# A change to a kernel

A Trainium2 kernel in Tile. Each change is traced through the code before it is run; then its result is given, and at the end why.

## The inputs

From the reference program:

~~~python
D_MODEL = 1024
BATCH = 1
SEQ = 512
DEPTH = 2
N_MIXERS = 2
RMS_EPS = 1e-6
GM_CHUNK = 128
GM_WIDTH = 2 * D_MODEL
GM_GROUPS = 8
GM_GROUP_DIM = GM_WIDTH // GM_GROUPS
RET_QK_DIM = 256
RET_HEADS = D_MODEL // RET_QK_DIM
RET_V_DIM = 2 * D_MODEL // RET_HEADS
RET_CHUNK = 128
ROPE_BASE = 10000.0
D_FF = 4 * D_MODEL
N_A = (DEPTH + 1) // 2
N_B = DEPTH // 2
kernel_name = "hybrid_gmlp_retention_trunk"
_drawn_inputs = setup_inputs
def setup_inputs(seed: int = 0) -> dict:
    key = jax.random.key(seed)
    ks = jax.random.split(key, 16)
    f32 = jnp.float32
    nrm = lambda k, shape, scale: jax.random.normal(k, shape, f32) * scale
    return {
        "x": nrm(ks[0], (BATCH, SEQ, D_MODEL), 1.0),
        "norm_mix_g": 1.0 + nrm(ks[1], (DEPTH, D_MODEL), 0.02),
        "norm_ffn_g": 1.0 + nrm(ks[2], (DEPTH, D_MODEL), 0.02),
        "a_w_in": nrm(ks[3], (N_A, D_MODEL, 2 * GM_WIDTH), D_MODEL ** -0.5),
        "a_b_in": nrm(ks[4], (N_A, 2 * GM_WIDTH), 0.02),
        "a_v_norm_g": 1.0 + nrm(ks[5], (N_A, GM_WIDTH), 0.02),
        "a_w_s": nrm(ks[6], (N_A, GM_GROUPS, GM_CHUNK, GM_CHUNK), GM_CHUNK ** -0.5),
        "a_b_s": 1.0 + nrm(ks[7], (N_A, GM_GROUPS, GM_CHUNK), 0.02),
        "a_w_out": nrm(ks[8], (N_A, GM_WIDTH, D_MODEL), GM_WIDTH ** -0.5),
        "b_w_in": nrm(ks[9], (N_B, D_MODEL, 2 * RET_HEADS * (RET_QK_DIM + RET_V_DIM)), D_MODEL ** -0.5),
        "b_head_norm_g": 1.0 + nrm(ks[10], (N_B, RET_HEADS * RET_V_DIM), 0.02),
        "b_w_out": nrm(ks[11], (N_B, RET_HEADS * RET_V_DIM, D_MODEL), (RET_HEADS * RET_V_DIM) ** -0.5),
        "mlp_w1": nrm(ks[12], (DEPTH, D_MODEL, D_FF), D_MODEL ** -0.5),
        "mlp_w2": nrm(ks[13], (DEPTH, D_FF, D_MODEL), D_FF ** -0.5),
        "final_norm_g": 1.0 + nrm(ks[14], (D_MODEL,), 0.02),
    }
def setup_inputs(seed=0):
    import zlib
    import numpy as np
    out = dict(_drawn_inputs(seed))
    spreads = {}
    factors = {'a_b_in': 2.947,
     'a_v_norm_g': 16.573,
     'a_b_s': 18.127,
     'b_head_norm_g': 147.601,
     'final_norm_g': 23.462,
     'norm_ffn_g': 4.578}
    for name, (base, spread) in spreads.items():
        noise = np.random.default_rng([zlib.crc32(name.encode()), seed]).standard_normal(out[name].shape)
        drawn = base * np.exp(spread * noise) if base else spread * noise
        out[name] = __import__('jax').numpy.asarray(drawn.astype(out[name].dtype))
    for name, factor in factors.items():
        out[name] = (out[name] * factor).astype(out[name].dtype)
    return out
~~~

## The kernel

This version passes the check below. Parts that the changes do not touch are left out, as marked.

~~~python
from contextlib import ExitStack
import numpy as np
import concourse.bass as bass
import concourse.tile as tile
from concourse import mybir
from concourse.masks import make_identity
from concourse._compat import with_exitstack
F32 = mybir.dt.float32
F32R = mybir.dt.float32r
I32 = mybir.dt.int32
AF = mybir.ActivationFunctionType
ALU = mybir.AluOpType
PSUM = bass.MemoryType.PSUM
P = 128
T = 512
D = 1024
KD = D // P
NT = T // P
FF = 4096
GW = 2048
H = 4
DK = 256
DV = 512
EPS = 1e-6
class Raw:
    def __init__(self, src, parts=1, adds=(), over=None):
        self.src, self.parts, self.tile, self.done = src, parts, None, 0
        self.adds, self.over, self.next, self.slot, self.split, self.uses = adds, over, None, None, 0, 0
        self.extra = True
        if over is not None:
            over.next = self
    def free(self):
        return self.split >= self.uses and (self.next is None or self.next.free())
class Piece:
    def __init__(self, raw, view, shape, raws=(), make=None, over=None):
        self.raws, self.view, self.shape = [raw, *raws], view, shape
        self.make, self.over = make, over
        self.src = self.hi = self.lo = None
def pieces_f(w, rows, cols):
    out = []
    for c in range(cols[0], cols[1], 256):
        raw = Raw(w[rows[0] : rows[1], c : c + 256].rearrange("(k p) n -> p k n", p=P))
        for i in range(2):
            out.append(Piece(raw, (slice(None), slice(None), slice(i * P, (i + 1) * P)), [P, 8, P]))
    return out
def pieces_t(w, rows, cols, parts=1):
    out = []
    for r in range(rows[0], rows[1], 512):
        raw = Raw(w[r : r + 512, cols[0] : cols[1]].rearrange("(k p) n -> p k n", p=P), parts)
        for i in range(2):
            out.append(Piece(raw, (slice(None), slice(2 * i, 2 * i + 2), slice(None)), [P, 2, 512]))
    return out
def pieces_o(w, rows, cols):
    out = []
    for c in range(cols[0], cols[1], 512):
        raw = Raw(w[rows[0] : rows[1], c : c + 512].rearrange("(k p) n -> p k n", p=P))
        for i in range(2):
            out.append(Piece(raw, (slice(None), slice(None), slice(i * 256, (i + 1) * 256)), [P, 4, 256]))
    return out
@with_exitstack
def trunk(ctx, tc, x, norm_mix_g, norm_ffn_g, a_w_in, a_b_in, a_v_norm_g, a_w_s, a_b_s, a_w_out,
          b_w_in, b_head_norm_g, b_w_out, mlp_w1, mlp_w2, final_norm_g, trig, decay, out):
    nc = tc.nc
    ctx.enter_context(tc.manual_schedule())
    keep = ctx.enter_context(tc.tile_pool(name="keep", bufs=1))
    wts = ctx.enter_context(tc.tile_pool(name="wts", bufs=3))
    bigp = ctx.enter_context(tc.tile_pool(name="bigp", bufs=17))
    work = ctx.enter_context(tc.tile_pool(name="work", bufs=2))
    psum = ctx.enter_context(tc.tile_pool(name="psum", bufs=6, space=PSUM))
    LOOK = 3
    extra = []
    def big(shape, dt, name):
        return bigp.tile(shape, dt, tag="big", name=name)
    def tmp(name, tag, bufs=2):
        return work.tile([P, T], F32, tag=tag, name=name, bufs=bufs)
    def zt(name):
        return tmp(name, "z", 4)
    def acc(name):
        return psum.tile([P, 512], F32, tag="acc", name=name, bufs=6)
    def mis(name):
        return psum.tile([P, 512], F32, tag="mis", name=name, bufs=2)
    def f32(ap):
        return ap.bitcast(F32)
    ident = keep.tile([P, P], F32, name="ident")
    onesr = keep.tile([P, P], F32R, name="onesr")
    rows = keep.tile([P, P], F32, name="rows")
    rows2 = keep.tile([16, P], F32, name="rows2")
    gT = keep.tile([P, 80], F32, name="gT")
    wide = keep.tile([P, D], F32, name="wide")
    rbc, r2bc = wide[:, 0:T], wide[:, T:D]
    r4 = keep.tile([P, NT], F32, name="r4")
    ssqv = keep.tile([P, NT, 4], F32, name="ssqv")
    rs4 = keep.tile([P, NT], F32, name="rs4")
    ssf = keep.tile([P, NT, 2], F32, name="ssf")
    ms0 = keep.tile([P, NT], F32, name="ms0")
    mhalf = keep.tile([P, 2 * NT], F32, name="mhalf")
# ... lines 97 to 103 stand in the diff
    make_identity(nc, ident)
    nc.gpsimd.memset(rows, 1.0)
    nc.gpsimd.memset(mhalf, -0.5)
    nc.gpsimd.memset(mone, -1.0)
    nc.gpsimd.tensor_tensor(out=two, in0=ident[:, 0:64], in1=ident[:, 64:P], op=ALU.add)
    vecs = [
        norm_mix_g.rearrange("l (k p) -> (l k) p", p=P),
        norm_ffn_g.rearrange("l (k p) -> (l k) p", p=P),
        a_v_norm_g.rearrange("l (k p) -> (l k) p", p=P),
        b_head_norm_g.rearrange("l (k p) -> (l k) p", p=P),
        a_b_in[0:1, 0:GW].rearrange("l (k p) -> (l k) p", p=P),
    ]
    nc.scalar.dma_start(out=rows2, in_=vecs[0])
    nc.scalar.activation(ssqv[:, 0, :], mhalf[:, 0:NT], AF.Gelu_apprx_tanh)
    nc.scalar.copy(out=onesr, in_=rows)
    MIX, FFN, VG, HG, BU = 0, 16, 32, 48, 64
    order, steps, raws, pending = [], [], [], []
    may, hold = {"extra": True}, []
    pos = {"raw": 0, "piece": 0, "low": 0, "done": 0}
    def load_part(r):
        s = r.src.shape[1] // r.parts
        i = r.done
        nc.sync.dma_start(out=r.tile[:, i * s : (i + 1) * s, :], in_=r.src[:, i * s : (i + 1) * s, :])
        r.done += 1
    def place(r):
        a, shape, name = raws.index(r), [P] + list(r.src.shape[1:]), f"raw{raws.index(r)}"
        if r.next is not None:
            return big(shape, F32, name)
        used = [x.slot for x in raws[:a] if x.slot is not None and not x.free()]
        if used.count("own") < 2:
            r.slot = "own"
            return wts.tile(shape, F32, tag="raw", name=name, bufs=2)
        for i, t in enumerate(extra if r.extra else ()):
            if i not in used:
                r.slot = i
                return t.rearrange("p (a b) -> p a b", a=shape[1])
        return None
    def load_raws():
        while pos["raw"] < len(raws):
            r = raws[pos["raw"]]
            if r.over is not None:
                if r.over.split < r.over.uses:
                    return
                r.tile, r.done = r.over.tile, r.parts
            elif r.tile is None:
                t = place(r)
                if t is None:
                    return
                r.tile = t
            while r.done < r.parts:
                load_part(r)
            if hold is not None:
                hold.append(r)
            else:
                add_up(r)
            pos["raw"] += 1
    def add_up(r):
        for src in r.adds:
            nc.gpsimd.dma_start(out=r.tile, in_=src, accum_op=ALU.add)
    def release():
        nonlocal hold
        held, hold = hold, None
        for r in held:
            add_up(r)
    def prep_tiles(i):
        p = order[i]
        p.hi = wts.tile(p.shape, F32R, tag="wH", name=f"wH{i}", bufs=4)
        p.lo = wts.tile(p.shape, F32R, tag="wL", name=f"wL{i}", bufs=3)
    def prep(upto, low=None):
        low = upto if low is None else low
        while pos["piece"] < min(upto, len(order)):
            p = order[pos["piece"]]
# ... lines 176 to 194 left out
    def launch(g):
        if next(g, "end") != "end":
            pending.append(g)
    def advance():
        for g in list(pending):
            if next(g, "end") == "end":
                pending.remove(g)
# ... lines 202 to 217 left out
    def do(fn):
        step(lambda: fn())
    def mm3(ps, ah, al, bh, bl, start, stop, resumed=False):
        for i, (a, b) in enumerate(((ah, bh), (ah, bl), (al, bh))):
            nc.tensor.matmul(ps, lhsT=a, rhs=b, start=start and i == 0, stop=stop and i == 2, skip_group_check=resumed)
    state = {}
# ... lines 224 to 236 left out
    def squares(k, gcol):
# ... lines 238 to 240 left out
        else:
            sq = tmp(f"sq{gcol}_{k}", "sq")
            nc.scalar.activation(sq, xT[k], AF.Square)
            nc.gpsimd.tensor_tensor(out=state["ssq"], in0=state["ssq"], in1=sq, op=ALU.add)
    def rsqrt(dst, a, n):
        nc.gpsimd.tensor_tensor(out=dst, in0=a, in1=mhalf[:, 0:n], op=ALU.pow)
# ... lines 247 to 251 left out
    def split(src, name, low=nc.vector):
        tag = "uz" if src.shape[1] == T else "small"
        hi, lo = [work.tile(list(src.shape), F32R, tag=tag, name=f"{name}_{i}", bufs=2) for i in range(2)]
        nc.scalar.copy(out=hi, in_=src)
        low.tensor_tensor(out=lo, in0=src, in1=f32(hi), op=ALU.subtract)
        return hi, lo
    def stats(ssq, dst, scale, name, power=mhalf):
        hi, lo = split(ssq, f"st_{name}", nc.gpsimd)
        yield
        ps = mis(f"st_{name}")
        nc.tensor.matmul(ps, lhsT=onesr, rhs=hi, start=True, stop=False)
        nc.tensor.matmul(ps, lhsT=onesr, rhs=lo, start=False, stop=True)
        own = tmp(f"own_{name}", "uz")
        a = work.tile([P, NT], F32, tag="ms", name=f"ms_{name}", bufs=2)
# ... lines 266 to 272 left out
    def wide_stats(ssq, dst, scale, name):
        hi, lo = split(ssq, f"st_{name}", nc.gpsimd)
        yield
        ps = mis(f"st_{name}")
        nc.tensor.matmul(ps, lhsT=onesr, rhs=hi, start=True, stop=False)
        nc.tensor.matmul(ps, lhsT=onesr, rhs=lo, start=False, stop=True)
        own = tmp(f"own_{name}", "uz")
        a, r = [work.tile([P, 8], F32, tag=t, name=f"{t}_{name}", bufs=1) for t in ("wa", "wr")]
        mask = two.unsqueeze(1).broadcast_to([P, 8, 64])
        nc.vector.tensor_tensor(out=by_half(own), in0=by_half(ps), in1=mask, op=ALU.mult)
        nc.vector.tensor_reduce(out=a, in_=by_half(own), op=ALU.add, axis=mybir.AxisListType.X)
        nc.vector.tensor_scalar(out=a, in0=a, scalar1=scale, scalar2=EPS, op0=ALU.mult, op1=ALU.add)
        rsqrt(r, a, 8)
        yield
        part = work.tile([P, 8], F32R, tag="wp", name=f"wp_{name}", bufs=1)
        nc.scalar.copy(out=part, in_=r)
        nc.vector.tensor_sub(out=part[64:P, :], in0=r[64:P, :], in1=f32(part[64:P, :]))
        dg = work.tile([P, T], F32R, tag="uz", name=f"dg_{name}", bufs=2)
        nc.vector.tensor_tensor(out=by_half(dg), in0=mask, in1=f32(part).unsqueeze(2).broadcast_to([P, 8, 64]), op=ALU.mult)
        yield
        ps = mis(f"bc_{name}")
        nc.tensor.matmul(ps, lhsT=onesr, rhs=dg, start=True, stop=True)
        nc.scalar.copy(out=dst, in_=ps)
# ... lines 296 to 302 left out
        ps = mis(f"bc_{name}")
        nc.tensor.matmul(ps, lhsT=onesr, rhs=d[0], start=True, stop=False)
        nc.tensor.matmul(ps, lhsT=onesr, rhs=d[1], start=False, stop=True)
        nc.scalar.copy(out=dst, in_=ps)
# ... lines 307 to 322 left out
    def feat(p, bufs, evac, name, behind=None, bank=acc, first=False):
        def run(p):
            ps = bank(name)
            mm_f(p, ps, *bufs(), range(8), 7)
            advance()
            refill()
            if first:
                launch(evac(ps))
            if behind:
                behind()
            if not first:
                launch(evac(ps))
        step(run, p)
    def feat_late(p, q, bufs, evacs, name, cut, behind=None):
        def run(p, q):
# ... lines 338 to 344 left out
            if behind:
                behind()
            launch(evacs[0](pa))
            launch(evacs[1](pb))
        step(run, p, q)
    def tokens(plist, bufs, evac, name, behind=None, last=None, banks=(acc,) * 4):
        accs = {}
        behind = behind or {}
        def one(i):
            def run(p):
                if i == 0:
                    for n in range(NT):
                        accs[n] = banks[n](f"{name}_{n}")
                aH, aL = bufs()
                for n in range(NT):
                    s = slice(n * P, (n + 1) * P)
                    for k in range(2):
                        kk = 2 * i + k
                        mm3(accs[n], aH[kk][:, s], aL[kk][:, s], p.hi[:, k, :], p.lo[:, k, :], kk == 0, kk == 7)
                advance()
                refill()
                if i in behind:
                    behind[i]()
                if i == 3:
                    for n in range(NT):
                        launch(evac(n, accs[n]))
            return run
        for i, p in enumerate(plist[:2] if last else plist):
            step(one(i), p)
        if last:
            step(lambda *ps: last(bufs, accs, evac, *ps), *plist[2:])
# ... lines 376 to 384 stand in the diff
        t4 = Raw(part(1, 0), adds=[part(1, 0)], over=t2)
        wraws = [Raw(part(0, 0)), t1, Raw(part(1, 0)), t2, Raw(part(1, 1)), Raw(part(0, 1), adds=[part(1, 1)]), t4]
        pl = [[Piece(r, (slice(None), slice(2 * i, 2 * i + 2), slice(None)), [P, 2, 512]) for i in range(2)] for r in wraws]
        parts, banks = {}, {}
        BANK = "acbacda" if apart else "acbacaa"
        FIRST = (0, 1, 2, 5) if apart else (0, 1, 2)
        OUT = [[((0, 0), ALU.add)], [((1, 1), ALU.add)], [((0, 0), ALU.add)], [((0, 1), ALU.subtract)], [((0, 1), ALU.add)],
               [((1, 1), ALU.subtract)], [((1, 0), ALU.add)]]
# ... lines 393 to 401 stand in the diff
        def one(s, i):
            then = dict(zip(plan, plan[1:])).get(s)
            def run(p):
                bk = BANK[s]
                if i == 0 and s in FIRST:
                    banks[bk] = [acc(f"sm{name}{bk}{t}") for t in range(2)]
                for t in range(2):
                    for k in range(2):
                        kk = 2 * i + k
                        mm3(banks[bk][t], *parts[s](kk, t), p.hi[:, k, :], p.lo[:, k, :], s in FIRST and kk == 0, kk == 3, True)
                advance()
                refill()
                if i == 0 and then is not None:
                    form(then)
                if (s, i) in behind:
                    behind[s, i]()
# ... lines 418 to 429 stand in the diff
        def ending(p, q):
            (m, n), op = OUT[plan[-1]][0]
            for t in range(2):
                bk = banks[BANK[plan[-1]]][t]
# ... lines 434 to 441 stand in the diff
                parts[s] = a(s)
        turns = [lambda s=s: [step(one(s, i), pl[s][i]) for i in range(2)] for s in plan]
        if last:
            turns[-1] = lambda: step(ending, *pl[plan[-1]])
        return t1, form, turns
    lo_t, hi_t = slice(0, T // 2), slice(T // 2, T)
    def half(v):
        return v.rearrange("p (k t) -> p k t", t=T // 2)
    def side_split(sp):
        return lambda k, t: tuple(sp[:, j, k, t * P : (t + 1) * P] for j in range(2))
    def side_acts(b, name):
        sums = {}
        def block(h, ts, c):
            return aF[b + h][:, 2 * c : 2 * c + 2, ts]
        def src(s, c):
            if s in (0, 2, 6):
                return block(*((0, lo_t), None, (1, lo_t), None, None, None, (1, hi_t))[s], c)
            if s == 1:
                sums["s", c] = half(tmp(f"sa{name}{c}", "uz"))
                nc.vector.tensor_sub(out=sums["s", c], in0=block(0, hi_t, c), in1=block(1, hi_t, c))
            elif s == 3:
                nc.vector.tensor_sub(out=sums["s", c], in0=sums["s", c], in1=block(0, lo_t, c))
            elif s == 4:
                nc.vector.tensor_add(out=sums["s", c], in0=sums["s", c], in1=block(1, lo_t, c))
            else:
                sums["d", c] = half(tmp(f"sd{name}{c}", "sq"))
                nc.vector.tensor_sub(out=sums["d", c], in0=block(0, lo_t, c), in1=block(0, hi_t, c))
                return sums["d", c]
            return sums["s", c]
        def make(s):
            sp = big([P, 2, 4, T // 2], F32R, f"sp{name}{s}")
            vs = []
            for c in range(2):
                vs.append(src(s, c))
                nc.scalar.copy(out=sp[:, 0, 2 * c : 2 * c + 2, :], in_=vs[c])
            for c in range(2):
                hi, lo = (sp[:, j, 2 * c : 2 * c + 2, :] for j in range(2))
                nc.vector.tensor_sub(out=lo, in0=vs[c], in1=f32(hi))
            return side_split(sp)
        return make
    def side_h(gcol, name):
        sums = {}
        def g(k):
            return gT[:, gcol + k : gcol + k + 1]
        def scaled(c, k0, ts):
# ... lines 487 to 495 left out
        def make(s):
            if s in (0, 2, 6):
                k0, t0 = ((0, 0), None, (4, 0), None, None, None, (4, 2))[s]
# ... lines 499 to 502 left out
            vs = []
# ... lines 504 to 517 left out
            for c in range(2):
                hi, lo = (sp[:, j, 2 * c : 2 * c + 2, :] for j in range(2))
# ... lines 520 to 526 left out
    v_raw, gu, yH, yL, bx = {}, {}, {}, {}, {}
# ... lines 528 to 541 left out
        ps = mis(f"g_t{lo}")
# ... lines 543 to 545 left out
        ps = (mis, acc)[k // 2 % 2](f"xt{k}")
# ... lines 547 to 569 left out
    def evac_v(j):
        def ev(n, ps):
            if n == 0:
                v_raw[j] = big([P, NT, 512], F32, f"v{j}")
            z, v = zt(f"vz{j}_{n}"), v_raw[j][:, n, :]
            nc.vector.scalar_tensor_tensor(out=z, in0=ps, scalar=r4[:, n : n + 1], in1=bx[j], op0=ALU.mult, op1=ALU.add)
            nc.scalar.activation(v, z, AF.Gelu_apprx_tanh)
            for _ in range(2 + n if j == 0 else 0):
                yield
            nc.scalar.activation(z, v, AF.Square, accum_out=ssqv[:, n, j : j + 1])
# ... lines 580 to 587 left out
        s = work.tile([P, NT], F32, tag="ms", name="ssv", bufs=2)
# ... lines 589 to 597 left out
    def evac_u(f):
        def ev(ps):
            j, c = f // 4, f % 4
            if c == 0:
                gu[j] = big([P, 4, T], F32, f"gu{j}")
            while "rbc" not in state:
                yield
            z = zt(f"uz{f}")
            nc.vector.tensor_mul(z, ps, rbc)
            nc.scalar.activation(gu[j][:, c, :], z, AF.Gelu_apprx_tanh, bias=gT[:, BU + f : BU + f + 1])
        return ev
    def gate(f):
        j, c, g = f // 4, f % 4, f // 2
        ps = mis(f"sg{f}")
        for n in range(NT):
            nc.tensor.matmul(ps[:, n * P : (n + 1) * P], lhsT=v_raw[j][:, n, c * P : (c + 1) * P], rhs=bx["ws"][:, 1, g, :], start=True, stop=True)
        def gen():
            if c == 0:
                yH[j] = big([P, 4, T], F32R, f"yH{j}")
                yL[j] = big([P, 4, T], F32R, f"yL{j}")
            s = zt(f"sg{f}")
            nc.vector.scalar_tensor_tensor(
                out=s.rearrange("p (n t) -> p n t", t=P),
                in0=ps.rearrange("p (n t) -> p n t", t=P),
                scalar=gT[:, VG + f : VG + f + 1],
                in1=bx["bs"][:, g : g + 1, :].broadcast_to([P, NT, P]),
                op0=ALU.mult,
                op1=ALU.add,
            )
            nc.gpsimd.tensor_tensor(out=s, in0=s, in1=gu[j][:, c, :], op=ALU.mult)
            yield
            nc.scalar.copy(out=yH[j][:, c, :], in_=s)
            yield
            nc.vector.tensor_sub(out=yL[j][:, c, :], in0=s, in1=f32(yH[j][:, c, :]))
        launch(gen())
    def evac_x(gcol=None, scaled=False):
        def ev(i, ps):
            if scaled:
                t = tmp(f"xs{i}", "uz")
                nc.vector.tensor_mul(t, ps, r2bc)
                nc.vector.tensor_add(xT[i], xT[i], t)
            else:
                nc.vector.tensor_add(xT[i], xT[i], ps)
            if gcol is not None:
                norm_chunk(i, gcol)
        return ev
    def out_piece(p, i, h, name, gcol=None, between=None, behind=None, act=None, bank=acc, scaled=False):
        ev = evac_x(gcol, scaled)
        hi, lo = act or (yH, yL)
        def run(p):
            for t in range(2):
                ps = bank(f"{name}{h}_{i}{t}")
                mm_o(p, t, ps, hi[h], lo[h])
                if t == 1:
                    advance()
                    refill()
                    if behind:
                        behind()
                elif between:
                    between()
                ev(2 * i + t, ps)
        step(run, p)
    def nxt(g, times=1):
        return lambda: [next(g, None) for _ in range(times)]
# ... lines 662 to 721 left out
        fresh.update((n, m) for n in range(2) for m in range(2))
# ... lines 723 to 739 left out
    for what in "puupupuupupupup":
# ... lines 741 to 775 left out
    aH, aL, aF, tok = {}, {}, {}, {}
    def evac_n(l, q, i):
        def ev(ps):
            b = 2 * q + i // 4
            if i % 4 == 0:
                aF[b] = big([P, 4, T], F32, f"aF{l}{q}_{i}")
            a = aF[b][:, i % 4, :]
            if l == 1:
                nc.scalar.activation(a, ps, AF.Relu)
                nc.scalar.activation(a, a, AF.Square)
                return iter(())
            return evac_0(ps, a, i)
# ... lines 788 to 801 left out
    def split_a(l, i):
# ... lines 803 to 806 left out
        h, lo, a = aH[b][:, i % 4, :], aL[b][:, i % 4, :], aF[b][:, i % 4, :]
        nc.scalar.copy(out=h, in_=a)
# ... lines 809 to 811 left out
    def dense(l, hooks):
        pl = pieces_f(mlp_w1[l], (0, D), (0, 1024))
# ... lines 814 to 817 left out
        for q in range(3 if l == 0 else 2):
            pl = pieces_f(mlp_w1[l], (0, D), (1024 * (q + 1), 1024 * (q + 2)))
            _, form, products = seven(mlp_w2[l], 1024 * q, 0, side_acts(2 * q, f"{l}{q}"), tok, f"{l}{q}", (0, 1, 2, 3, 5, 4, 6) if q == 2 else range(7), scaled=l == 1)
            do(lambda f=form: f(0))
            i = j = 0
            for what in "upupupupuupuupp" if q == 2 else "upupupupupupupu":
# ... lines 824 to 828 left out
                else:
                    feat(pl[i], hs, evac_n(l, q + 1, i), f"up{l}{q + 1}_{i}", bank=mis)
                    i += 1
                    if q == 2 and i == 8:
                        do(lambda: [split_a(l, i) for i in range(2)])
        if l == 0:
            do(lambda: extra.clear())
    def got_rbc(l, g):
        next(g, None)
        state["rbc", l] = True
    nrm_f0 = norm("ffn0")
    def tok0():
        for c in range(2):
            tok[c] = big([P, NT, 512], F32, f"ytok{c}")
        fresh.update((n, m) for n in range(2) for m in range(2))
    def down_last(gcol, ahead):
        pl = pieces_f(mlp_w2[0], (3072, 4096), (0, D))
        ev = evac_x(gcol)
        def back(i):
            ps = mis(f"yt{i}")
            for n in range(NT):
                nc.tensor.transpose(ps[:, n * P : (n + 1) * P], tok[i // 4][:, n, (i % 4) * P : (i % 4 + 1) * P], ident)
            nc.vector.tensor_add(xT[i], xT[i], ps)
        def evac(i):
            return lambda ps: (ev(i, ps), iter(()))[1]
        feat_late(pl[0], pl[1], last_acts, (evac(0), evac(1)), "dn0", 4, lambda: (back(0), back(1)))
        for i in range(2, 8):
            feat(pl[i], last_acts, evac(i), f"dn0_{i}", lambda i=i: back(i))
            if i in ahead:
                ahead[i]()
    do(tok0)
    dense(0, {2: nxt(nrm_f0), 3: nxt(nrm_f0), 4: nxt(nrm_f0), 5: lambda: got_rbc(0, nrm_f0)})
# ... lines 861 to 892 stand in the diff
            yield
        m = [zt(f"m{h}{which}{i}") for i in range(4)]
        nc.vector.tensor_mul(m[0], pa, cos)
        nc.vector.tensor_mul(m[3], pa, sin)
        nc.vector.tensor_mul(m[1], pb, sin)
        nc.vector.tensor_mul(m[2], pb, cos)
        nc.gpsimd.tensor_tensor(out=m[0], in0=m[0], in1=m[1], op=ALU.subtract)
        nc.gpsimd.tensor_tensor(out=m[2], in0=m[2], in1=m[3], op=ALU.add)
        yield
        if h == 0:
            yield
        for i, mm in ((0, m[0]), (1, m[2])):
# ... lines 905 to 911 stand in the diff
            pl = pieces_f(bw, (0, D), (c0, c0 + DK))
            got = []
            def evac(ps, which=which, got=got):
                got.append(ps)
# ... lines 916 to 935 stand in the diff
        qh, ql = qk[h]
        n = T - j * P
        ps = mis(f"sc{h}{j}")
        js, iss = slice(j * P, (j + 1) * P), slice(j * P, T)
        for d in range(2):
            mm3(ps[:, :n], qh[:, 2 + d, js], ql[:, 2 + d, js], qh[:, d, iss], ql[:, d, iss], d == 0, d == 1)
# ... lines 942 to 1065 stand in the diff
            tok[c] = big([P, NT, 512], F32, f"xtok{c}")
        ps = mis(f"tt{c}{n}")
        for k in range(4):
            nc.tensor.transpose(ps[:, k * P : (k + 1) * P], xT[4 * c + k][:, n * P : (n + 1) * P], ident)
        nc.scalar.copy(out=tok[c][:, n, :], in_=ps)
    nrm_f1 = norm_squares("ffn1")
    def half_done(n, c):
        xv = tok[c][:, n, :]
        nc.scalar.activation(tmp(f"fsq{c}{n}", "sq"), xv, AF.Square, accum_out=ssf[:, n, c : c + 1])
        nc.vector.tensor_scalar(out=ms0[:, n : n + 1], in0=ssf[:, n, c : c + 1], scalar1=1.0 / D, scalar2=EPS, op0=ALU.mult, op1=ALU.add)
        nc.gpsimd.tensor_tensor(out=xv, in0=xv, in1=wide[:, 512 * c : 512 * (c + 1)], op=ALU.mult)
    fin = {}
    def total(n, c):
        nc.scalar.activation(tmp(f"fsq{c}{n}", "sq"), tok[c][:, n, :], AF.Square, accum_out=ssf[:, n, c : c + 1])
    def root(n, c):
        a, y = [work.tile([P, 1], F32, tag=f"f{i}", name=f"f{i}_{n}", bufs=2) for i in "ay"]
        nc.vector.scalar_tensor_tensor(out=a, in0=ssf[:, n, c : c + 1], scalar=1.0 / D, in1=ms0[:, n : n + 1], op0=ALU.mult, op1=ALU.add)
        rsqrt(y, a, 1)
        fin[n] = y
    def way_out(n, c):
        for i in (0, 1) if c is None else (c, 1 - c):
            cols, o = slice(512 * i, 512 * (i + 1)), zt(f"out{i}{n}")
            if i == c:
                nc.vector.scalar_tensor_tensor(out=o, in0=tok[i][:, n, :], scalar=fin[n], in1=wide[:, cols], op0=ALU.mult, op1=ALU.mult)
            else:
                nc.scalar.activation(o, tok[i][:, n, :], AF.Copy, scale=fin[n])
            (nc.sync if i == c or c is None else nc.scalar).dma_start(out=out[0, n * P : (n + 1) * P, cols], in_=o)
    def first_out():
        prep(len(order))
# ... lines 1095 to 1119 left out
    pl = pieces_f(mlp_w1[1], (0, D), (3072, 4096))
    hooks2, hooks3 = {}, {}
    _, form2, prod2 = seven(mlp_w2[1], 2048, 0, side_acts(4, "12"), tok, "12", (0, 1, 2, 3, 5, 4, 6), hooks2, scaled=True)
# ... lines 1123 to 1132 left out
    left = {"p": list(prod2), "P": list(prod3)}
    for what in "upupuupuupuuppPpPPPPPP":
# ... lines 1135 to 1146 left out
        raws[0].tile = raws[0].tile or place(raws[0])
# ... lines 1148 to 1160 left out
        for _ in range(n):
# ... lines 1162 to 1168 left out
    for fn, ps in steps:
# ... lines 1170 to 1176 left out
def _tables():
# ... lines 1178 to 1182 left out
    trig = np.stack([np.cos(ang).T, np.sin(ang).T], axis=1).astype(f)
    lg = np.log((f(1.0) - f(2.0) ** (f(-5.0) - np.arange(H, dtype=f))).astype(f)).astype(np.float64)
    diff = np.arange(T)[None, :] - np.arange(P)[:, None]
    dec = np.where(diff[None] >= 0, np.exp(lg[:, None, None] * np.maximum(diff, 0)[None]), 0.0)
    dec = (dec * DK**-0.5).astype(f).transpose(1, 0, 2)
    return np.ascontiguousarray(trig), np.ascontiguousarray(dec)
def kernel(**inputs):
# ... lines 1190 to 1194 left out
    trig, dec = _tables()
    given = [(n, inputs[n]) for n in _INS] + [("trig", trig), ("decay", dec)]
    for name, a in given:
        a = np.ascontiguousarray(a)
        arrays[f"in_{name}_dram"] = a
        args.append(nc.dram_tensor(f"in_{name}_dram", a.shape, mybir.dt.from_np(a.dtype), kind="ExternalInput").ap())
    for i, (shape, dtype) in enumerate(_OUTS):
        dt = mybir.dt.from_np(np.dtype(dtype))
        args.append(nc.dram_tensor(f"out_{i}_dram", shape, dt, kind="ExternalOutput").ap())
# ... lines 1204 to 1208 left out
~~~

## The check

Each version is built for the chip and then run in the instruction-level simulator with its race detector on. The run must end, and the outputs must be finite and agree with the reference within bounds. A version can fail by a data race, a semaphore race, a deadlock, NaN or inf, wrong values, a read of memory that it has not written, or a refusal by the build. The simulator fills memory that was never written with NaN and refuses most reads of bytes that still belong to an earlier tile. Tile gives a tile its slot at its first write; tiles of one tag take their slots in the order in which the code first writes them, while other ready work may be reordered; a deadlock over slots is found when the kernel is built.

## Change 1, to the kernel above

~~~diff
--- before.py
+++ after.py
@@ -97,7 +97,10 @@
     two = keep.tile([P, 64], F32, name="two")
     mone = keep.tile([P, NT], F32, name="mone")
     r2s = keep.tile([P, 2, NT], F32, name="r2s")
-    keep.tile([P, 264], F32, name="fill")
+    ssh = keep.tile([P, H, NT], F32, name="ssh")
+    msh = keep.tile([P, H, NT], F32, name="msh")
+    rh = keep.tile([P, H, NT], F32, name="rh")
+    keep.tile([P, 216], F32, name="fill")
     xT2 = [big([P, 4, T], F32, f"xT{b}") for b in range(2)]
     xT = [xT2[k // 4][:, k % 4, :] for k in range(KD)]
     hH, hL = [None] * KD, [None] * KD
@@ -376,9 +379,9 @@
     def hs():
         return hH, hL
     fresh = set()
-    def seven(w, row, col, a, dst, name, plan=range(7), behind={}, after={}, last=None, apart=False, scaled=False):
+    def seven(w, row, col, a, dst, name, plan=range(7), behind={}, after={}, last=None, apart=False, scaled=False, swap=False):
         def part(i, j):
-            r, c = row + 512 * i, col + 512 * j
+            r, c = row + 512 * i, col + 512 * (1 - j if swap else j)
             return w[r : r + 512, c : c + 512].rearrange("(k p) n -> p k n", p=P)
         t1 = Raw(part(0, 0), adds=[part(0, 1)])
         t2 = Raw(part(1, 1), adds=[part(1, 1)], over=t1)
@@ -393,9 +396,12 @@
         if apart:
             OUT[3].append(((1, 1), ALU.subtract))
             OUT[5].append(((1, 0), ALU.add))
-        def add_to(v, m, op, bank):
-            if scaled:
-                sign = op == ALU.subtract
+        def add_to(m, n, t, op, bank):
+            m, n = 2 * m + t, 1 - n if swap else n
+            v, sign = dst[n][:, m, :], op == ALU.subtract
+            if (n, m // 2) in fresh:
+                nc.scalar.activation(v, bank, AF.Copy, scale=-1.0 if sign else 1.0)
+            elif scaled:
                 nc.vector.scalar_tensor_tensor(out=v, in0=bank, scalar=r2s[:, int(sign), m : m + 1], in1=v, op0=ALU.mult, op1=ALU.add)
             else:
                 nc.vector.tensor_tensor(out=v, in0=v, in1=bank, op=op)
@@ -418,12 +424,8 @@
                 if i == 1:
                     for (m, n), op in OUT[s]:
                         for t in range(2):
-                            v = dst[n][:, 2 * m + t, :]
-                            if (n, m) in fresh:
-                                nc.scalar.activation(v, banks[bk][t], AF.Copy, scale=1.0 if op == ALU.add else -1.0)
-                            else:
-                                add_to(v, 2 * m + t, op, banks[bk][t])
-                        fresh.discard((n, m))
+                            add_to(m, n, t, op, banks[bk][t])
+                        fresh.discard((1 - n if swap else n, m))
                     if s in after:
                         after[s]()
             return run
@@ -434,8 +436,7 @@
                 for kk in range(4):
                     r = (p, q)[kk // 2]
                     mm3(bk, *parts[plan[-1]](kk, t), r.hi[:, kk % 2, :], r.lo[:, kk % 2, :], False, kk == 3, True)
-                v = dst[n][:, 2 * m + t, :]
-                add_to(v, 2 * m + t, op, bk)
+                add_to(m, n, t, op, bk)
                 last(t)
         def form(s):
             if s not in parts:
@@ -861,32 +862,65 @@
     do(flush)
     bw = b_w_in[0]
     QW, KW, VW, GWT = 0, H * DK, 2 * H * DK, 2 * H * DK + H * DV
-    vF, hooks = {}, {}
-    t1, form_v, vprod = seven(bw, 0, VW, side_h(MIX + 8, "v"), vF, "v", range(7), hooks)
-    down_last(MIX + 8, {4: lambda: raws.append(t1)})
+    POFF = [0, 512, 896, 1152]
+    tab, qk, vv, pp = {}, {}, {}, {}
+    class Lazy(dict):
+        def __init__(self, name):
+            self.name = name
+        def __missing__(self, n):
+            self[n] = big([P, NT, DV], F32, f"{self.name}{n}")
+            return self[n]
+    vF, gF = [Lazy("vF0"), Lazy("vF2")], [Lazy("gF0"), Lazy("gF2")]
+    def kept(make):
+        made = {}
+        def a(s):
+            if s not in made:
+                made[s] = make(s)
+            return made[s]
+        return a
+    def side_f(name):
+        hF = {}
+        sums = side_acts(8, name)
+        def whole(b):
+            aF[8 + b] = hF[b] = big([P, 4, T], F32, f"hF{b}")
+            for i in range(4):
+                nc.vector.tensor_add(out=hF[b][:, i, :], in0=f32(hH[4 * b + i]), in1=f32(hL[4 * b + i]))
+        def make(s):
+            if s in (0, 2, 6):
+                k0, t0 = {0: (0, 0), 2: (4, 0), 6: (4, 2)}[s]
+                return lambda k, t: tuple(v[k0 + k][:, (t0 + t) * P : (t0 + t + 1) * P] for v in (hH, hL))
+            return sums(s)
+        return whole, make
+    def twofold(c, dst, side, name, plan, hooks, swap=False):
+        return seven(bw, 0, c, side, dst, name, plan, hooks, swap=swap)
+    PLAN_G = (1, 4, 0, 3, 5, 2, 6)
+    hooksV, hooksG = [{}, {}], [{}, {}]
+    whole, make_f = side_f("x")
+    sides = [kept(side_h(MIX + 8, "v")), kept(make_f)]
+    tV, form_v, prodV = zip(*[twofold(VW + 1024 * i, vF[i], sides[i], "vw"[i], range(7), hooksV[i]) for i in range(2)])
+    tG, form_g, prodG = zip(*[twofold(GWT + 1024 * i, gF[i], sides[i], "gj"[i], PLAN_G, hooksG[i], True) for i in range(2)])
+    down_last(MIX + 8, {4: lambda: raws.append(tV[0])})
     nrm1 = norm("mix1", True)
-    tab, qk, vv, pp, oo, gt = {}, {}, {}, {}, {}, {}
-    POFF = [0, 512, 896, 1152]
-    def load_b():
-        tab["t"] = big([P, 4, T], F32, "tab")
-        tab["raw"] = [zt(f"trg{i}") for i in range(2)]
-        for i in range(2):
-            nc.sync.dma_start(out=tab["raw"][i], in_=trig[:, i, :])
-        load_decay(0)
+    def values(h):
+        return vF[h // 2][h % 2]
+    def gates(h):
+        return gF[h // 2][h % 2]
     def load_decay(h):
-        nc.sync.dma_start(out=tab["t"][:, 2:4, :], in_=decay[:, h : h + 2, :])
-    def trig_scaled():
-        for i in range(2):
-            nc.vector.tensor_mul(tab["t"][:, i, :], tab["raw"][i], rbc)
+        tab[h] = tmp(f"dec{h}", "ssq", 1)
+        nc.sync.dma_start(out=tab[h], in_=decay[:, h, :])
     def split_v(h, ns):
         if 0 in ns:
             vv[h] = [big([P, NT, DV], F32R, f"vv{n}{h}") for n in "HL"]
         for n in ns:
-            hi, lo, v = vv[h][0][:, n, :], vv[h][1][:, n, :], vF[h][:, n, :]
+            hi, lo, v = vv[h][0][:, n, :], vv[h][1][:, n, :], values(h)[:, n, :]
             nc.scalar.activation(hi, v, AF.Copy, scale=r4[:, n : n + 1])
             nc.vector.scalar_tensor_tensor(out=lo, in0=v, scalar=r4[:, n : n + 1], in1=f32(hi), op0=ALU.mult, op1=ALU.subtract)
+    def silu(h, ns):
+        for n in ns:
+            g = gates(h)[:, n, :]
+            nc.scalar.activation(g, g, AF.Silu, scale=r4[:, n : n + 1])
     def rope(h, which, pa, pb):
-        cos, sin = tab["t"][:, 0, :], tab["t"][:, 1, :]
+        cos, sin = rbc, r2bc
         if which == 0:
             qk[h] = (big([P, 4, T], F32R, f"qkH{h}"), big([P, 4, T], F32R, f"qkL{h}"))
         while "tab" not in state:
@@ -905,7 +939,7 @@
             hi, lo = qk[h][0][:, 2 * which + i, :], qk[h][1][:, 2 * which + i, :]
             nc.scalar.copy(out=hi, in_=mm)
             nc.vector.tensor_sub(out=lo, in0=mm, in1=f32(hi))
-    def qk_pieces(h, behind, banks=acc):
+    def qk_pieces(h, behind={}, banks=(acc, mis)):
         out = []
         for which in range(2):
             c0 = (QW, KW)[which] + h * DK
@@ -916,20 +950,8 @@
                 return rope(h, which, *got) if len(got) == 2 else iter(())
             for i in range(2):
                 n = 2 * which + i
-                out.append(lambda p=pl[i], evac=evac, n=n, bank=(acc, banks)[which]: feat(p, hs, evac, f"qk{h}{n}", behind.get(n), bank, h > 0))
+                out.append(lambda p=pl[i], evac=evac, n=n, bank=banks[which]: feat(p, hs, evac, f"qk{h}{n}", behind.get(n), bank, h > 0))
         return out
-    def qk_unit(h, behind={}):
-        for p in qk_pieces(h, behind):
-            p()
-    def evac_vv(h):
-        def ev(n, ps):
-            if n == 0:
-                vv[h] = (big([P, NT, DV], F32R, f"vvH{h}"), big([P, NT, DV], F32R, f"vvL{h}"))
-            hi, lo = vv[h][0][:, n, :], vv[h][1][:, n, :]
-            nc.scalar.activation(hi, ps, AF.Copy, scale=r4[:, n : n + 1])
-            nc.vector.scalar_tensor_tensor(out=lo, in0=ps, scalar=r4[:, n : n + 1], in1=f32(hi), op0=ALU.mult, op1=ALU.subtract)
-            return iter(())
-        return ev
     def scores(h, j):
         if j == 0:
             pp[h] = (big([P, 1280], F32R, f"pH{h}"), big([P, 1280], F32R, f"pL{h}"))
@@ -942,124 +964,97 @@
         def gen():
             pm = tmp(f"pm{h}{j}", "sq")
             hi, lo = pp[h][0][:, POFF[j] : POFF[j] + n], pp[h][1][:, POFF[j] : POFF[j] + n]
-            nc.vector.tensor_mul(pm[:, :n], ps[:, :n], tab["t"][:, 2 + h % 2, :n])
+            nc.vector.tensor_mul(pm[:, :n], ps[:, :n], tab[h][:, :n])
             nc.scalar.copy(out=hi, in_=pm[:, :n])
             yield
             nc.vector.tensor_sub(out=lo, in0=pm[:, :n], in1=f32(hi))
+            if j == NT - 1 and h + 1 < H:
+                load_decay(h + 1)
         launch(gen())
-    def av(h, c):
-        if c == 0:
-            oo[h] = gt[h] if h < 3 else big([P, 4, T], F32, f"o{h}")
+    def av(h, n):
         vhi, vlo = vv[h]
         ph, pl = pp[h]
-        ps = mis(f"av{h}{c}")
-        cs = slice(c * P, (c + 1) * P)
-        for j in range(NT):
-            s = slice(POFF[j], POFF[j] + T - j * P)
-            mm3(ps[:, j * P :], vhi[:, j, cs], vlo[:, j, cs], ph[:, s], pl[:, s], j == 0, j == NT - 1)
+        ps = mis(f"av{h}{n}")
+        for j in range(n + 1):
+            s = slice(POFF[j] + (n - j) * P, POFF[j] + (n - j + 1) * P)
+            mm3(ps, ph[:, s], pl[:, s], vhi[:, j, :], vlo[:, j, :], j == 0, j == n)
         def gen():
-            o = oo[h][:, c, :]
-            if c == 0:
-                state["ssqh"] = tmp(f"ssqh{h}", "ssq", 1)
-                nc.scalar.activation(state["ssqh"], ps, AF.Square)
-            else:
-                sq = tmp(f"sqh{h}{c}", "sq")
-                nc.scalar.activation(sq, ps, AF.Square)
-                nc.gpsimd.tensor_tensor(out=state["ssqh"], in0=state["ssqh"], in1=sq, op=ALU.add)
-            gain = gT[:, HG + 4 * h + c : HG + 4 * h + c + 1]
-            if h < 3:
-                nc.vector.scalar_tensor_tensor(out=o, in0=ps, scalar=gain, in1=o, op0=ALU.mult, op1=ALU.mult)
-                return
-            nc.scalar.activation(o, ps, AF.Copy, scale=gain)
+            y, ss, ms, r = gates(h)[:, n, :], ssh[:, h, n : n + 1], msh[:, h, n : n + 1], rh[:, h, n : n + 1]
+            nc.scalar.activation(tmp(f"sqh{h}{n}", "sq"), ps, AF.Square, accum_out=ss)
+            nc.vector.tensor_tensor(out=y, in0=ps, in1=y, op=ALU.mult)
             yield
-            yield
-            nc.vector.tensor_mul(o, o, gt[h][:, c, :])
+            nc.vector.tensor_scalar(out=ms, in0=ss, scalar1=1.0 / DV, scalar2=EPS, op0=ALU.mult, op1=ALU.add)
+            rsqrt(r, ms, 1)
+            nc.scalar.activation(y, y, AF.Copy, scale=r)
         launch(gen())
-    def head_norm(h):
-        yield from wide_stats(state["ssqh"], r2bc, 1.0 / DV, f"h{h}")
-    def make_y(h, cs):
-        if 0 in cs:
+    def turned(h, c):
+        if c == 0:
             yH[h] = big([P, 4, T], F32R, f"ryH{h}")
             yL[h] = big([P, 4, T], F32R, f"ryL{h}")
-        def gen():
-            for c in cs:
-                nc.vector.tensor_mul(oo[h][:, c, :], oo[h][:, c, :], r2bc)
-                nc.scalar.copy(out=yH[h][:, c, :], in_=oo[h][:, c, :])
-            for c in cs:
-                nc.vector.tensor_sub(out=yL[h][:, c, :], in0=oo[h][:, c, :], in1=f32(yH[h][:, c, :]))
-            return
-            yield
-        launch(gen())
-    def evac_g(h, c):
-        def ev(ps):
-            if c == 0:
-                gt[h] = big([P, 4, T], F32, f"gt{h}")
-            z = zt(f"gz{h}{c}")
-            nc.vector.tensor_mul(z, ps, rbc)
-            nc.scalar.activation(gt[h][:, c, :], z, AF.Silu)
-            return iter(())
-        return ev
-    def v_unit(h, behind=None):
-        tokens(pieces_t(bw, (0, D), (VW + h * DV, VW + (h + 1) * DV)), hs, evac_vv(h), f"vv{h}", behind)
-    def g_pieces(h, behind={}, banks=(acc,) * 4):
-        pl = pieces_f(bw, (0, D), (GWT + h * DV, GWT + (h + 1) * DV))
-        return [lambda i=i: feat(pl[i], hs, evac_g(h, i), f"g{h}_{i}", behind.get(i), banks[i]) for i in range(4)]
-    def g_unit(h, behind):
-        for p in g_pieces(h, behind):
-            p()
-    def o_unit(h, gcol=None, behind=None):
-        behind = behind or {}
+        ps = mis(f"yt{h}{c}")
+        for n in range(NT):
+            nc.tensor.transpose(ps[:, n * P : (n + 1) * P], gates(h)[:, n, c * P : (c + 1) * P], ident)
+        g = gT[:, HG + 4 * h + c : HG + 4 * h + c + 1]
+        hi, lo = yH[h][:, c, :], yL[h][:, c, :]
+        nc.scalar.activation(hi, ps, AF.Copy, scale=g)
+        nc.vector.scalar_tensor_tensor(out=lo, in0=ps, scalar=g, in1=f32(hi), op0=ALU.mult, op1=ALU.subtract)
+    def o_pieces(h, behind={}, gcol=None):
         pl = pieces_o(b_w_out[0], (h * DV, (h + 1) * DV), (0, D))
-        for i in range(4):
-            out_piece(pl[i], i, h, "ro", gcol, between=behind.get((i, 0)), behind=behind.get(i))
-    def each(fn, h):
-        return {i: (lambda i=i: fn(h, i)) for i in range(4)}
-    def finish_head(h):
-        g = head_norm(h)
-        return {0: nxt(g, 3), (2, 0): nxt(g), 2: lambda: make_y(h, (0, 1)), 3: lambda: make_y(h, (2, 3))}
-    def both(*fns):
+        return [lambda i=i: out_piece(pl[i], i, h, "ro", gcol, between=behind.get((i, 0)), behind=behind.get(i)) for i in range(4)]
+    def seq(*fns):
         return lambda: [f() for f in fns]
-    def with_scores(h, of):
-        hn, sc = head_norm(of), each(scores, h)
-        fin = {0: nxt(hn), 1: nxt(hn, 2), 2: both(nxt(hn), lambda: make_y(of, (0, 1))), 3: lambda: make_y(of, (2, 3))}
-        return {i: both(sc[i], fin[i]) for i in range(4)}
+    def some(fn, h, ns):
+        return lambda: [(advance(), fn(h, n)) for n in ns]
+    def anew():
+        fresh.update((n, m) for n in range(2) for m in range(2))
     def begin_values():
-        extra.extend(big([P, 2048], F32, f"morev{i}") for i in range(2))
-        fresh.update((n, m) for n in range(2) for m in range(2))
-        for n in range(2):
-            vF[n] = big([P, NT, DV], F32, f"vF{n}")
-        load_b()
-        form_v(0)
+        anew()
+        tab["raw"] = [zt(f"trg{i}") for i in range(2)]
+        for i in range(2):
+            nc.sync.dma_start(out=tab["raw"][i], in_=trig[:, i, :])
+        form_v[0](0)
     def norm_ready():
         next(nrm1, None)
-        trig_scaled()
+        nc.vector.tensor_mul(r2bc, tab["raw"][1], rbc)
+        nc.vector.tensor_mul(rbc, tab["raw"][0], rbc)
         state["tab"] = True
-    hooks.update({(0, 0): nxt(nrm1), (1, 0): norm_ready})
+        load_decay(0)
+    def take(what, **of):
+        left = {k: list(v) for k, v in of.items()}
+        for w in what:
+            left[w].pop(0)()
+    hooksV[0].update({(0, 0): nxt(nrm1), (1, 0): norm_ready})
     do(begin_values)
-    turns = qk_pieces(0, {0: nxt(nrm1, 2)}, mis) + g_pieces(0, banks=(acc, mis) * 2)
-    vprod[0]()
-    turns[0]()
-    for p, t in zip(vprod[1:], turns[1:]):
-        t()
-        p()
-    turns[7]()
-    may["extra"] = False
-    do(lambda: extra.clear())
-    sc = each(scores, 0)
-    qk_unit(1, {0: both(sc[0], lambda: split_v(0, range(4))), 1: sc[1], 2: sc[2], 3: sc[3]})
-    g_unit(1, each(av, 0))
-    vs = with_scores(1, 0)
-    v_unit(2, {0: vs[0], 1: both(vs[1], lambda: split_v(1, (0, 1))), 2: both(lambda: split_v(1, (2, 3)), vs[2]), 3: vs[3]})
-    do(lambda: load_decay(2))
-    g_unit(2, each(av, 1))
-    o_unit(0, behind=finish_head(1))
-    qk_unit(2)
-    o_unit(1, behind=each(scores, 2))
-    qk_unit(3, each(av, 2))
-    v_unit(3, with_scores(3, 2))
-    g_unit(3, each(av, 3))
-    o_unit(2, behind=finish_head(3))
-    o_unit(H - 1, gcol=FFN + 8)
+    take("vqvqvqvqvvv", v=prodV[0], q=qk_pieces(0, {0: nxt(nrm1, 2)}, (mis, mis)))
+    do(lambda: (extra.clear(), anew(), form_g[0](1)))
+    raws.append(tG[0])
+    hooksG[0].update({
+        (4, 0): some(scores, 0, (0,)), (4, 1): some(scores, 0, (1,)), (0, 0): some(scores, 0, (2,)), (0, 1): some(scores, 0, (3,)),
+        (3, 0): lambda: split_v(0, (0, 1)), (3, 1): lambda: split_v(0, (2, 3)),
+        (2, 0): lambda: silu(0, range(4)),
+        (2, 1): some(av, 0, (0, 1)), (6, 0): some(av, 0, (2,)), (6, 1): some(av, 0, (3,)),
+    })
+    take("gggqgqgqgqg", g=prodG[0], q=qk_pieces(1))
+    take("qqqq", q=qk_pieces(2, {0: some(scores, 1, (0, 1)), 1: seq(some(scores, 1, (2, 3)), lambda: split_v(1, (0, 1))),
+                                 2: seq(some(turned, 0, (0, 1)), lambda: (split_v(1, (2, 3)), silu(1, (0, 1)))), 3: seq(some(turned, 0, (2, 3)), lambda: silu(1, (2, 3)))}, (acc, acc)))
+    take("oooo", o=o_pieces(0, {0: some(av, 1, (0, 1)), 1: some(av, 1, (2,)), 2: seq(some(av, 1, (3,)), lambda: whole(0)), 3: lambda: whole(1)}))
+    raws.append(tV[1])
+    do(lambda: (anew(), form_v[1](0)))
+    hooksV[1].update({(0, 0): some(turned, 1, (0, 1)), (0, 1): some(turned, 1, (2, 3))})
+    take("vovovoovvvv", v=prodV[1], o=o_pieces(1))
+    do(lambda: (anew(), form_g[1](1)))
+    raws.append(tG[1])
+    hooksG[1].update({
+        (4, 0): some(scores, 2, (0,)), (4, 1): some(scores, 2, (1,)), (0, 0): some(scores, 2, (2,)), (0, 1): some(scores, 2, (3,)),
+        (3, 0): lambda: split_v(2, (0, 1)), (3, 1): lambda: split_v(2, (2, 3)),
+        (2, 0): lambda: silu(2, range(4)),
+        (2, 1): some(av, 2, (0, 1)), (6, 0): some(av, 2, (2,)), (6, 1): some(av, 2, (3,)),
+    })
+    take("gggqgqgqqgg", g=prodG[1], q=qk_pieces(3))
+    do(lambda: (some(scores, 3, range(4))(), split_v(3, range(4)), silu(3, range(4))))
+    do(lambda: some(turned, 2, range(4))())
+    take("oooo", o=o_pieces(2, {0: some(av, 3, (0, 1)), 1: some(av, 3, (2, 3)), 2: some(turned, 3, (0, 1)), 3: some(turned, 3, (2, 3))}))
+    take("oooo", o=o_pieces(3, {}, FFN + 8))
     may["extra"] = True
     def to_tokens(c, n):
         if n == 0:
~~~

### Trace

1. Hunks in order.
 - Hunk 1: the `fill` tile of 264 floats becomes `ssh`, `msh`, `rh` (16 floats each) plus a fill of 216.
 - Hunk 2: `seven` gains `swap`, which exchanges weight columns.
 - Hunks 3 to 5: `add_to` now takes (m, n, t), handles `fresh`, and is called from `one` and `ending`.
 - Hunk 6: retention becomes four `twofold` products (V0, G0, V1, G1) with kept sides, Lazy outputs, decay in tag `ssq`, and rope tables in `wide`.
 - Hunk 7: `rope` reads `rbc`, `r2bc`.
 - Hunk 8: `qk_pieces` takes a pair of banks; `qk_unit` and `evac_vv` go.
 - Hunk 9: `av` yields token rows, `turned` transposes them, and a new order of steps uses `bigp` (17 slots), `acc` (6) and `mis` (2).

2. Space in `keep`: 3 × 16 + 216 = 264 floats, and 64 B and 864 B are multiples of 32 B. The total is unchanged.

3. Does `swap` keep the algebra? `part(i, j)` reads column block 1-j everywhere, and `add_to` writes `dst[1-n]`. `fresh` is tested as `(n, m // 2)` after the remap and discarded as `(1 - n, m)`, the same key. For s=1, OUT (1,1) goes to dst[0], rows 2 and 3. Consistent.

4. Does `PLAN_G` (1,4,0,3,5,2,6) break banks or sides? BANK is "acbacaa": c takes 1 then 4; a takes 0, 3, 5, 6; b takes 2. Each is opened by a FIRST member. `side_acts` changes its sum in place at 1, 3, 4, so making 4 before 3 would be wrong. `kept` returns what the V pass made in order 0 to 6, so G only reads finished splits. `t2` over `t1` is used at 3 and `t4` at 6, still in order.

5. Rope tables: `norm_ready` writes `r2bc` from `rbc` first, then overwrites `rbc`; `rope` waits on `state["tab"]`. Good. `load_decay(0)` takes tag `ssq`, bufs 1, after nrm1's sum; `load_decay(h+1)` follows the last multiply of head h.

6. PSUM: head 0's q chunk holds one `mis` while nrm1 uses the other for `st_` and then `bc_`. In G0, q of head 1 sits in `acc` next to bank a, and bank b opens at s=2 after rope has read. Only one `mis` is left for `av` at (2,1), but its generator reads it before its yield. VectorE reads one PSUM operand in `y = ps * y` and in `turned`. Legal.

7. Slots of `bigp`, which have no margin. Long-lived: xT 2, and hH/hL 4 taken as four tiles of [P,4,T], since `hs` covers eight chunks (their creation is left out). G0 at (4,0): xT 2, h 4, vF 2, gF 1, splits 3, 4 and 5 3, qk0 2, `t1` 1 = 15, plus pH0/pL0 = 17. At s=0 split 4 has gone and the second gF comes: 17. At (3,0) qk0 has gone and vv0 comes: 17. After s=3, split 3 and head 0's vF have gone: 15, plus qk1 = 17. It fits.

8. V1: at s=2, xT 2, h 4, hF 2, qk2 2, `t1` 1, yH1/yL1 2, vF 2, splits 1 and 3 2 = 17. At s=4, hF1 was last read when split 4 was made, so split 5 and an early `tG[1]` give 17 again. It fits.

9. The stretch between, `take("qqqq", q=qk_pieces(2...))`. Is `tV[1]` already placed there? It is appended after the pieces of o_pieces(0), so `load_raws` meets it directly after that unit's second raw, B. `place` gives any raw with `next` a `big` tile without a limit, and the loop has no lookahead bound. B needs fewer than two "own" raws unfree, that is, head 2's K raw fully split. K's last piece belongs to step n=3, so it is split at the latest in the refill of step n=2; with `LOOK = 3` and three `wL` buffers, probably at n=0 or n=1. So B, and `tV[1]` at once after it, are loaded by about n=1. `refill` and the rest of `prep` are left out, so the exact step is not shown.

10. Running it. Step n=0: xT 2, h 4, vF head 1 1, gates 2, qk1 2 = 11; pp1 comes: 13; `tV[1]`: 14. Step n=1: `launch` computes rope's products, and `advance()` inside `some(scores, 1, (2, 3))` writes qk2: 16. After scores(1,3), qk1 goes and `split_v(1, (0, 1))` writes vv1: 16.

11. Step n=2, hook `seq(some(turned, 0, (0, 1)), lambda: (split_v(1, (2, 3)), ...))`. Live: xT 2, h 4, `tV[1]` 1, head 1's vF 1, gates 2, pp1 2, vv1 2, qk2 2 = 16. `turned(0, 0)` first writes yH0 (17), then yL0 (18). Seventeen exist.

12. What could free one? Head 1's vF needs `split_v(1, (2, 3))`, whose `lo` is a VectorE write behind yL0's VectorE write in the same program; gates(0) needs `turned(0, 3)`, a step later; pp1 and vv1 need `av(1, ...)` in o_pieces(0); `tV[1]` is needed until V1. VectorE's queue is strict FIFO, as the Trainium skill's PSUM page states, and `manual_schedule` suggests the written order is kept. All releases stand behind the blocked write: a cycle over slots. Without `tV[1]` the count is exactly 17, so the finding hangs on step 9.

13. Remaining places: `whole(0)` follows `av(1, 3)`, which frees pp1 and vv1, so hF fits. G1 repeats G0's counts. `ssh`, `msh`, `rh` are written column by column before they are read. The removed `may["extra"] = False` is harmless while `extra` is empty. `av` masks by using only j ≤ n, and `POFF` slices stay below 1280.

14. Weighing: values, banks and operands hold. The one count that exceeds its limit is `bigp` at yL0, 18 against 17, if `tV[1]` is prefetched by step n=2, as the printed loop indicates. The forecast is a deadlock over slots found at the build; were the load one step later, the version would likely pass.

Verdict before the run: it deadlocks (chance of passing: 45 in 100).

### Result

The version deadlocked.

~~~text
DeadlockException: Deadlock detected!
Tile raw91_5777 (needed by I-5778, InstDMACopy from kernel.py::129) is waiting for a slot of tag 'raw' of pool 'wts' (bufs=2); all of that tag's slots are held by raw88_5541, raw89_5646.
Tile ryL0_5727 (needed by I-5734, InstTensorScalarPtr from kernel.py::1000) is waiting for a slot of tag 'big' of pool 'bigp' (bufs=17); all of that tag's slots are held by gF00_5072, gF01_5191, hH0_4283, hH4_4415, hL0_4284, hL4_4416, pH1_5593, pL1_5594, qkH2_5651, qkL2_5652, raw90_5648, ryH0_5726, vF01_4699, vvH1_5688, vvL1_5689, xT0_91, xT1_92.
Tile yt02_5793 (needed by I-5794, InstMatmult from kernel.py::996) is waiting for a slot of tag 'mis' of pool 'psum' (bufs=2); all of that tag's slots are held by yt00_5728, yt01_5735.
If the tiles on a line above must be live at the same time, raise bufs= for their tag or give some of them another tag.
  line 1199, in kernel: with _tile.TileContext(nc) as tc:
~~~

## Trying a fix

Steps 9 to 12 found it: `raw90` is `tV[1]`, which with `ryH0` and 15 others fills the 17 `big` slots before `ryL0`; `raw91` and `yt02` queue behind. `vF01` needs only `split_v(1, (2, 3))`, written after `turned` in the same hook. The repair can put that last read first.

~~~diff
--- before.py
+++ after.py
@@ -1037,5 +1037,5 @@
     take("gggqgqgqgqg", g=prodG[0], q=qk_pieces(1))
     take("qqqq", q=qk_pieces(2, {0: some(scores, 1, (0, 1)), 1: seq(some(scores, 1, (2, 3)), lambda: split_v(1, (0, 1))),
-                                 2: seq(some(turned, 0, (0, 1)), lambda: (split_v(1, (2, 3)), silu(1, (0, 1)))), 3: seq(some(turned, 0, (2, 3)), lambda: silu(1, (2, 3)))}, (acc, acc)))
+                                 2: seq(lambda: (split_v(1, (2, 3)), silu(1, (0, 1))), some(turned, 0, (0, 1))), 3: seq(some(turned, 0, (2, 3)), lambda: silu(1, (2, 3)))}, (acc, acc)))
     take("oooo", o=o_pieces(0, {0: some(av, 1, (0, 1)), 1: some(av, 1, (2,)), 2: seq(some(av, 1, (3,)), lambda: whole(0)), 3: lambda: whole(1)}))
     raws.append(tV[1])
~~~

Sixteen `big` tiles stand at the hook; splitting head 1's last rows releases `vF01`, leaving 15, and `yH0` and `yL0` make exactly 17. No new tile is added, and the prefetch of `tV[1]` stays. The recount of V1 with `tG[1]` loaded early, and of G1, also peaks at 17. These later counts have no margin, and left-out lines or wrong values beyond the old stop remain the main risk. Chance of passing: 72 in 100.

The patched version passed the check.

The run confirms that reading head 1's last value rows before `turned(0, 0)` frees the slot in time, with `tV[1]` still prefetched. It does not prove the forecast's exact counts of 17, only that no later wait closes a cycle; the patched version was not run on a chip. The patch cures the fault and undoes no part of the change. It gives up writing head 0's first two `turned` chunks ahead of head 1's last splits and first `silu` calls.

## Why change 1 failed

The rule: a live tile needs one of its tag's `bufs` slots, as the message says, and a wait for a slot is safe only if the release does not stand behind the waiting write.

Before the change only one `seven` served retention, so no raw with a `next` followed among retention's later products. The change adds such raws. `place` gives them a `big` tile without a limit, and `load_raws` stops only where `place` returns `None` or an `over` raw is not yet split.

On a chip. The build stops while the instructions are being ordered, so no program exists and nothing reaches a chip.

The trace in hindsight. The forecast was right, and steps 9 to 12 decided it.

Step 10 puts the load too early: "Step n=0: ... `tV[1]`: 14". `raw90_5648` is numbered after `pH1_5593`, which the n=0 hook creates after that step's `refill()`, and before `qkH2_5651`. The load therefore belongs to the refill of n=1, where the count is 14, then 16 with qk2; the later totals stand.

Two smaller slips change nothing. Step 1 places the `rope` edit in hunk 7; it is the end of hunk 6, and hunk 7 changes only the signature of `qk_pieces`. Step 4 says that `side_acts` changes its sum in place at 1, 3 and 4; at 1 it writes a new temporary, and only 3 and 4 change it in place.

The result settles step 9's open doubt, which rested on the left-out `refill` and the rest of `prep`. Step 12's reading of `manual_schedule` was a guess that fits the reported wait. The 17s of step 8 lie after the stop, so the failing run does not test them. The patched version leaves the place of `tV[1]` in the load order as it was and passes, which agrees with step 8's finding that V1 fits, though a pass shows no exact count.

To carry over. When a change fills a pool to its last slot, count the prefetched tiles too: find the earliest refill at which a loader without a lookahead bound can take a slot, and add it to the live set at every write before its use. Where the count is too high, look in the same hook for a last read that can be written before the new tile.
